# A change to a kernel

A Trainium2 kernel in Tile. Each change is traced through the code before it is run; then its result is given, and at the end why.

## The inputs

From the reference program:

~~~python
D_MODEL = 1024
BATCH = 1
SEQ = 1024
DEPTH = 2
GRID_W = 64
CTX_LEN = 256
HEAD_DIM = 64
NORM_EPS = 1e-6
ATT_HEADS = 4
ATT_KV_HEADS = 2
ATT_GROUP = ATT_HEADS // ATT_KV_HEADS
ATT_WIDTH = ATT_HEADS * HEAD_DIM
WINDOW = 128
ATT_BLOCK = 128
ROPE_BASE = 10000.0
SSD_HEADS = 6
SSD_HEAD_DIM = 64
SSD_GROUPS = 2
SSD_STATE = 128
SSD_CHUNK = 128
SSD_CONV_W = 5
SSD_D_INNER = SSD_HEADS * SSD_HEAD_DIM
SSD_CONV_CH = SSD_D_INNER + 2 * SSD_GROUPS * SSD_STATE
DN_HEADS = 6
DN_HEAD_K = 64
DN_HEAD_V = 64
DN_CHUNK = 64
DN_CONV_W = 5
DN_D_K = DN_HEADS * DN_HEAD_K
DN_D_V = DN_HEADS * DN_HEAD_V
DN_CONV_CH = 2 * DN_D_K + DN_D_V
D_MIX = ATT_WIDTH + SSD_D_INNER + DN_D_V
D_FF = 4 * D_MODEL
IN_SIZES = (ATT_WIDTH, ATT_KV_HEADS * HEAD_DIM, ATT_KV_HEADS * HEAD_DIM,
            SSD_CONV_CH, SSD_D_INNER, 2 * SSD_HEADS,
            DN_CONV_CH, DN_D_V, 2 * DN_HEADS, 2 * DN_HEADS)
D_IN = sum(IN_SIZES)
kernel_name = 'hymba_ssd_swa_gdn_prefix_dit'
~~~

The reference program's inputs, by name, type and shape:

~~~text
x: float32 [1, 1024, 1024]
c: float32 [1, 1024]
ctx: float32 [1, 256, 1024]
c_ctx: float32 [1024]
w_ada: float32 [2, 1024, 6144]
b_ada: float32 [2, 6144]
norm_g: float32 [2, 4, 1024]
w_in: float32 [2, 1024, 3364]
w_out: float32 [2, 1024, 1024]
attn_sink: float32 [2, 4]
ssd_conv_w: float32 [2, 896, 5]
ssd_conv_b: float32 [2, 896]
ssd_A_log: float32 [2, 2, 6]
ssd_dt_bias: float32 [2, 2, 6]
ssd_D: float32 [2, 6]
ssd_norm_g: float32 [2, 384]
dn_conv_w: float32 [2, 1152, 5]
dn_A_log: float32 [2, 2, 6]
dn_dt_bias: float32 [2, 2, 6]
dn_norm_g: float32 [2, 64]
w_mlp1: float32 [2, 1024, 4096]
w_mlp2: float32 [2, 4096, 1024]
~~~

## The kernel

This version passes the check below. Parts that the changes do not touch are left out, as marked.

~~~python
from contextlib import ExitStack
import numpy as np
import concourse.bass as bass
import concourse.tile as tile
from concourse import mybir
from concourse._compat import with_exitstack
F32 = mybir.dt.float32
F32R = mybir.dt.float32r
BF16 = mybir.dt.bfloat16
AF = mybir.ActivationFunctionType
ALU = mybir.AluOpType
AX = mybir.AxisListType
MULT, ADD, SUB, MAX = ALU.mult, ALU.add, ALU.subtract, ALU.max
D = 1024
LT = 1024
LC = 256
T = LT + LC
KB = D // 128
DEPTH = 2
DFF = 4 * D
EPS = 1e-6
NU = T // 128
CHUNKS = ((0, 256), (256, 512), (768, 512))
# ... lines 24 to 30 stand in the diff
UPOS = {u: (b, i) for b, us in enumerate(UB) for i, u in enumerate(us)}
def _consts():
    p = np.arange(128)[:, None]
    f = np.arange(128)[None, :]
    same = (p // 64) == (f // 64)
    c = {}
    c["ident"] = p == f
    c["ones"] = (p >= 0) & (f >= 0)
    c["uinc"] = p <= f
    c["linc"] = p >= f
    c["ustr"] = p < f
    c["lstr"] = p > f
    for n in ("uinc", "linc", "ustr", "lstr"):
# ... lines 44 to 67 left out
        ps = row if d < 32 else col
# ... lines 69 to 73 left out
def _fm(w, cols):
    w = w[:, :, cols]
    n = w.shape[2] // 128
    return np.ascontiguousarray(w.reshape(DEPTH, KB, 128, n, 128).transpose(0, 3, 2, 1, 4))
def _rows(v):
    return np.broadcast_to(v.reshape(DEPTH, 1, -1), (DEPTH, 128, int(np.prod(v.shape[1:]))))
def _prep(i):
# ... lines 81 to 91 left out
    a = np.arange
    win = f["w_in"]
    fm = np.concatenate([
        a(2188, 2572), a(1804, 2188), a(2572, 2956),
        a(512, 1408),
        a(0, 64), a(128, 192), a(64, 128), a(192, 256), a(256, 384),
        a(2956, 3340), a(1408, 1792), a(384, 512)])
    o["winf"] = _fm(win, fm)
    g = win[:, :, np.concatenate([a(1792, 1804), a(3340, 3364)])]
    o["wing"] = g.reshape(DEPTH, KB, 128, 36).transpose(0, 2, 1, 3)
    o["wout"] = _fm(f["w_out"], a(D))
    o["w1"] = _fm(f["w_mlp1"], a(DFF))
    o["w2"] = f["w_mlp2"].reshape(DEPTH, 8, 4, 128, KB, 128).transpose(0, 1, 4, 3, 2, 5)
    dcw = f["dn_conv_w"].reshape(DEPTH, 9, 128, 5)[:, [3, 4, 5, 0, 1, 2, 6, 7, 8]]
    cw = np.concatenate([dcw, f["ssd_conv_w"].reshape(DEPTH, 7, 128, 5)], axis=1)
    o["convw"] = cw.transpose(0, 2, 1, 3)
    o["convb"] = f["ssd_conv_b"].reshape(DEPTH, 7, 128).transpose(0, 2, 1)
    o["prm"] = np.concatenate([_rows(f[n]) for n in (
        "ssd_dt_bias", "dn_dt_bias", "ssd_A_log", "dn_A_log", "attn_sink", "ssd_D")], axis=2)
    o["sng"] = f["ssd_norm_g"].reshape(DEPTH, 3, 128).transpose(0, 2, 1)
    o["dng"] = np.concatenate([f["dn_norm_g"]] * 2, axis=1).reshape(DEPTH, 128, 1)
# ... lines 113 to 118 left out
def kernel_body(ctx: ExitStack, tc: tile.TileContext, a: dict, out: bass.AP, dbg=None):
    nc = tc.nc
    V, S, G, P = nc.vector, nc.scalar, nc.gpsimd, nc.tensor
    PSUM = bass.MemoryType.PSUM
    dram = ctx.enter_context(tc.tile_pool(name="dram", bufs=1, space=bass.MemoryType.DRAM))
    cp = ctx.enter_context(tc.tile_pool(name="cp", bufs=1))
    mp = ctx.enter_context(tc.tile_pool(name="mp", bufs=1))
# ... lines 126 to 128 left out
    C = {n: cst[:, i] for i, n in enumerate(CN[:NF])}
    identb = cp.tile([128, 128], BF16, name="identb")
    V.tensor_copy(out=identb, in_=C["ident"])
    CB, CR = {}, {}
    with tc.tile_pool(name="cs0", bufs=1) as c0:
        cs2 = c0.tile([128, len(CN) - NF, 128], F32, name="cs2")
        nc.sync.dma_start(out=cs2, in_=csrc[:, NF:])
        for i, n in enumerate(CN[NF:]):
# ... lines 137 to 140 left out
    mhalf = cp.tile([128, 6], F32, name="mhalf")
    V.memset(mhalf, -0.5)
    epst = cp.tile([128, 1], F32, name="epst")
    V.memset(epst, EPS)
    sc = cp.tile([128, KB, 32], F32, name="sc")
    nc.sync.dma_start(out=sc, in_=a["cv"])
    S.activation(out=sc, in_=sc, func=AF.Silu)
    wp = ctx.enter_context(tc.tile_pool(name="wp", bufs=3))
    def split_w(src, eng, b=128):
        n = src.shape[1]
        raw = wp.tile([128, 512], F32, tag="raw", name="raw")
        nc.sync.dma_start(out=raw[:, :n], in_=src)
        wh = wp.tile([128, 512], F32R, tag="wh", name="wh", bufs=2)
        wl = wp.tile([128, 512], F32R, tag="wl", name="wl", bufs=2)
        S.copy(out=wh[:, :n], in_=raw[:, :n])
        eng.tensor_tensor(out=wl[:, :n], in0=raw[:, :n], in1=wh[:, :n].bitcast(F32), op=SUB)
        return [w[:, :n].rearrange("p (a b) -> p a b", b=b) for w in (wh, wl)]
    def proj(src, pss, xs, eng):
        for g in range(2):
            wh, wl = split_w(src[:, 4 * g:4 * g + 4].rearrange("p a b -> p (a b)"), eng)
            for ci, ps in pss.items():
                n = CHUNKS[ci][1]
                for k in range(4):
                    for j, (w_, x_) in enumerate(((wh, xs[ci][0]), (wh, xs[ci][1]), (wl, xs[ci][0]))):
                        P.matmul(out=ps[:, :n], lhsT=w_[:, k], rhs=x_[:, 4 * g + k, :n],
# ... lines 166 to 173 left out
        V.tensor_scalar(out=ngt, in0=ngt, scalar1=-1.0, scalar2=None, op0=MULT)
        mods[l] = [mod, bt, ngt, {}, {}]
    def ada(l, g, ap_, pp, sbp=None):
        mod, bt, ngt, s1s, ggs = mods[l]
        ps = pp.tile([128, 512], F32, tag="aps", name="aps")
# ... lines 179 to 185 left out
        sb = sbp.tile([128, 512], F32, tag="t2", name="asb", bufs=4) if sbp else ap_.tile([128, 512], F32, tag="asb", name="asb", bufs=1)
        S.copy(out=sb, in_=ps)
# ... lines 188 to 196 left out
        if g in (0, 2):
            w_ = g // 2
            s1 = mp.tile([128, KB, 2], F32, tag=f"s1{w_}{l}", name=f"s1{w_}{l}")
# ... lines 200 to 212 left out
        S.activation(out=y[:, :n], in_=ps[:, :n], func=AF.Abs_reciprocal_sqrt, scale=scale, bias=epst)
        h = tile_("h")
        S.activation(out=h[:, :n], in_=y[:, :n], func=AF.Square, scale=float(np.sqrt(0.5 * scale)))
        V.scalar_tensor_tensor(out=h[:, :n], in0=ps[:, :n], scalar=EPS / scale, in1=h[:, :n], op0=ADD, op1=MULT)
        V.scalar_tensor_tensor(out=y[:, :n], in0=h[:, :n], scalar=1.5, in1=y[:, :n], op0=SUB, op1=MULT)
        return y
    def rstd_of(src, n, tile_, pp):
        accs = []
        for half in range(2):
            acc = tile_("acc")
            eng = V if half == 0 else G
# ... lines 224 to 229 left out
        ps = pp[0].tile([128, 512], F32, tag=pp[1], name="nps")
        V.tensor_tensor(out=accs[0][:, :n], in0=accs[0][:, :n], in1=accs[1][:, :n], op=ADD)
        P.matmul(out=ps[:, :n], lhsT=C["ones"], rhs=accs[0][:, :n], start=True, stop=True)
        return nrsqrt(ps, n, 1.0 / D, tile_)
    def prenorm(l, w, y, c, hi, lo, tile_, pp):
        n = y.shape[2]
        s1, sh = mods[l][3][w], mods[l][0][:, 24 * w:24 * w + 8]
# ... lines 237 to 248 left out
    def postnorm(l, w, y, c, hsrc, tile_, pp):
        n = y.shape[2]
        res = not isinstance(hsrc, bass.AP) or hsrc.shape[0] == 128
# ... lines 252 to 262 left out
    def mixer_params(l):
        t = mp.tile([128, 58], F32, tag="prm", name="prm")
# ... lines 265 to 269 left out
        sg = mp.tile([128, 3], F32, tag="sg", name="sg")
# ... lines 271 to 274 left out
        S.activation(out=ae, in_=t[:, 24:48], func=AF.Exp)
        sk8 = mp.tile([128, 4], F32, tag="sk8", name="sk8")
        V.tensor_scalar(out=sk8, in0=t[:, 48:52], scalar1=8.0, scalar2=None, op0=MULT)
        return dict(dtb=t[:, 0:24], ae=ae, sink=t[:, 48:52], sk8=sk8, Dp=t[:, 52:58], cw=cw, cb=cb, sg=sg, dg=dg)
    def gates(l, ap_, pool, prm):
        raw = ap_
        x = pool.tile([128, NU, 24], F32, name="gx")
        V.tensor_tensor(out=x, in0=raw[:, :, 0:24], in1=prm["dtb"].unsqueeze(1).to_broadcast([128, NU, 24]), op=ADD)
        e = pool.tile([128, NU, 24], F32, name="ge")
        S.activation(out=e, in_=x, func=AF.Abs)
        S.activation(out=e, in_=e, func=AF.Exp, scale=-1.0)
        z = pool.tile([128, NU, 24], F32, name="gz")
        V.tensor_scalar(out=z, in0=e, scalar1=2.0, scalar2=None, op0=ADD)
        V.reciprocal(out=z, in_=z)
        V.tensor_tensor(out=z, in0=z, in1=e, op=MULT)
        w = pool.tile([128, NU, 24], F32, name="gw")
        V.tensor_tensor(out=w, in0=z, in1=z, op=MULT)
        V.tensor_scalar(out=e, in0=w, scalar1=2.0 / 17, scalar2=None, op0=MULT)
        for k in (15, 13, 11, 9, 7, 5, 3):
            V.scalar_tensor_tensor(out=e, in0=e, scalar=2.0 / k, in1=w, op0=ADD, op1=MULT)
        V.scalar_tensor_tensor(out=e, in0=e, scalar=2.0, in1=z, op0=ADD, op1=MULT)
        sp = mp.tile([128, NU, 24], F32, tag="sp", name="sp")
        V.scalar_tensor_tensor(out=sp, in0=x, scalar=0.0, in1=e, op0=MAX, op1=ADD)
        ag = mp.tile([128, NU, 24], F32, tag="ag", name="ag")
        V.scalar_tensor_tensor(out=ag, in0=sp, scalar=-1.0, in1=prm["ae"].unsqueeze(1).to_broadcast([128, NU, 24]), op0=MULT, op1=MULT)
        beta = mp.tile([128, NU, 12], F32, tag="beta", name="beta")
        S.activation(out=beta, in_=raw[:, :, 24:36], func=AF.Sigmoid)
        return sp, ag, beta
    def in_proj(l, hl, prm, R, es):
        last = l == DEPTH - 1
        ip = es.enter_context(tc.tile_pool(name=f"ip{l}", bufs=2))
        i1 = es.enter_context(tc.tile_pool(name=f"i1{l}", bufs=1))
        pp = es.enter_context(tc.tile_pool(name=f"ipp{l}", bufs=3, space=PSUM))
# ... lines 308 to 315 left out
            pss = {ci: pp.tile([128, 512], F32, tag="ps", name="ps") for ci in cis}
            proj(a["winf"][l, bi], pss, hl, G)
            return [CHUNKS[ci] + (pss[ci],) for ci in cis]
        def pre_conv(bi, cis):
            pss = {ci: pp.tile([128, 512], F32, tag="ps", name="ps") for ci in cis}
            proj(a["winf"][l, bi], pss, hl, G)
            for ci in cis:
                t0, n = CHUNKS[ci]
# ... lines 324 to 367 left out
        def gate_cols(gs, cis):
            pss = {ci: pp.tile([128, 512], F32, tag="ps", name="ps") for ci in cis}
            wh, wl = split_w(a["wing"][l].rearrange("p a b -> p (a b)"), G, b=36)
            for ci, ps in pss.items():
                t0, n = CHUNKS[ci]
# ... lines 373 to 424 left out
        def rest():
            sr = R["ssd"]
# ... lines 427 to 480 left out
        def gate_z():
            for j in range(3):
# ... lines 483 to 485 left out
                t0 = LC if last else 0
                nc.sync.dma_start(out=R["zg"][j, :, t0:], in_=s[:, t0:])
        return first, open_rest, rest_v, rest, gate_z
    def gdn_setup(l, ag, beta, R, es, pp):
        gp1 = es.enter_context(tc.tile_pool(name=f"gp1{l}", bufs=1, side="right"))
# ... lines 491 to 493 left out
        V.tensor_copy(out=gh, in_=g)
        gl = gp1.tile([128, NU, 2, 6], F32, name="gl")
        V.tensor_tensor(out=gl, in0=g, in1=gh.bitcast(F32), op=SUB)
        def seg(lt, x):
            ps = pp.tile([128, 512], F32, tag="pq", name="seg")
            P.matmul(out=ps[:, :60], lhsT=lt, rhs=x, start=True, stop=True)
            return ps[:, :60].rearrange("p (u h) -> p u h", h=6)
# ... lines 501 to 523 left out
        ps = pp.tile([128, 512], F32, tag="pq", name="egT")
        P.transpose(out=ps[:120, :128], in_=egt.rearrange("p h d u -> p (h d u)"), identity=C["ident"])
        egs = gp1.tile([120, 128], F32, name="egs")
        S.copy(out=egs, in_=ps[:120, :128])
# ... lines 528 to 530 left out
    def gdn_local(l, parts, R, es):
        last = l == DEPTH - 1
        gh, gl, _, nbeta, _ = parts
        gp2 = es.enter_context(tc.tile_pool(name=f"gp2{l}", bufs=2, side="right"))
        pp = es.enter_context(tc.tile_pool(name=f"gpp{l}", bufs=4, space=PSUM, side="right"))
        bc = lambda x: x.unsqueeze(2).to_broadcast([128, 6, 64])
# ... lines 537 to 541 left out
        def prep(u, Ls):
            skip = last and u < 2
# ... lines 544 to 549 left out
            ams = []
            for d in range(2):
                for x in (gh.bitcast(F32), gl):
                    t = gp2.tile([128, 6, 64], F32R, tag="am", name="am", bufs=4)
# ... lines 554 to 556 left out
            for hh in range(2):
                ps = pp.tile([128, 512], F32, tag="pp", name="kk")
                kk = ps[:, :384].rearrange("p (h x) -> p h x", h=3)
                for h3 in range(3):
                    for c in range(2):
                        cs = slice(64 * c, 64 * c + 64)
# ... lines 563 to 567 left out
                ps = pp.tile([128, 512], F32, tag="pp", name="gD")
# ... lines 569 to 573 left out
            for d in range(2):
                E = gp2.tile([128, 6, 64], F32, tag="E", name="E")
# ... lines 576 to 594 left out
        def invert(b, Ls):
# ... lines 596 to 623 left out
            for d in range(2):
# ... lines 625 to 630 left out
                for n0 in (0, 15):
                    ps = pp.tile([128, 512], F32, tag="pp", name="gQ")
                    q_ = ps[:, :480].rearrange("p (n j) -> p n j", j=32)
                    for n in range(15):
                        for sa, sb in zip(sas[d], sbs[d]):
                            P.matmul(out=q_[sb, n], lhsT=L[sa, n0 + n, cb], rhs=Xr[sa, d, n0 + n], start=True, stop=True,
                                     tile_position=(sa.start, sb.start))
# ... lines 638 to 640 left out
                for n0 in (0, 15):
                    ps = pp.tile([128, 512], F32, tag="pp", name="gT")
                    q_ = ps[:, :480].rearrange("p (n j) -> p n j", j=32)
                    for n in range(15):
                        for sa, sb in zip(sas[d], sbs[d]):
                            P.matmul(out=q_[sa, n], lhsT=Q[sb, n0 + n], rhs=L[sb, n0 + n, cb], start=True, stop=True,
                                     tile_position=(sb.start, sa.start))
# ... lines 648 to 666 left out
    def rank(kind, i):
        tc.cur_priority = base[0] + PRI[kind][0] + i * PRI[kind][1]
    def gdn_scan(l, egl, R, prm, es):
        last = l == DEPTH - 1
        gp1 = es.enter_context(tc.tile_pool(name=f"gc1{l}", bufs=1, side="right"))
        gp2 = es.enter_context(tc.tile_pool(name=f"gc2{l}", bufs=2, side="right"))
        gpc = es.enter_context(tc.tile_pool(name=f"gpc{l}", bufs=1, space=PSUM, side="right"))
        oacc = gp1.tile([128, NU, 6, 64], F32, name="oacc")
        def finish(u):
# ... lines 676 to 688 left out
            nc.sync.dma_start(out=R["mix"][5:8, :, u * 128:u * 128 + 128].rearrange("j p t -> p j t"), in_=z)
# ... lines 690 to 694 left out
        for s in range(2 * NU):
            rank("c", s)
            cs_ = (s, rfirst(s))
            skip = last and s < 4
            end = s == 2 * NU - 1
            nr = 2 if skip else 4
            r = gp2.tile([128, 4, 6, 64], F32, tag="stp", name="stp")
            nc.sync.dma_start(out=r[:, :nr], in_=R["step"][s][:, :nr * 384].rearrange("p (a h i) -> p a h i", a=nr, h=6))
            W = gp2.tile([128, 2, 6, 64], F32, tag="sW", name="sW")
            v = gp2.tile([128, 6, 64], F32, tag="sv", name="sv")
            for d, (ch, cs) in enumerate(zip(cs_, halves)):
                src = R["gdn"][ch // 2][64 * (ch % 2):64 * (ch % 2) + 64]
                nc.sync.dma_start(out=v[cs].rearrange("p h i -> p (h i)"), in_=src[:, 1152:1536])
                if not end:
                    nc.sync.dma_start(out=W[halves[1 - d], d].rearrange("p h i -> p (h i)"), in_=src[:, 768 + 768 * d:1152 + 768 * d])
                    G.tensor_tensor(out=W[cs, d], in0=C["ident"][cs, cs].unsqueeze(1).to_broadcast([64, 6, 64]),
                                    in1=egl[cs, s].unsqueeze(2).to_broadcast([64, 6, 64]), op=MULT)
            vps = gpc.tile([128, 512], F32, tag="vps", name="vps")
            vp = vps[:, :384].rearrange("p (h v) -> p h v", h=6)
            for h in range(6):
                for d, cs in enumerate(halves):
                    P.matmul(out=vp[cs, h], lhsT=r[cs, 1, h], rhs=X[cs, d, h], start=True, stop=True)
            vd = gp2.tile([128, 6, 64], F32, tag="vd", name="vd", bufs=1)
            V.tensor_tensor(out=vd, in0=vp, in1=v, op=SUB)
            tps = gpc.tile([128, 512], F32, tag="vps", name="tps")
            tp_ = tps[:, :384].rearrange("p (h v) -> p h v", h=6)
            for h in range(6):
                for d, cs in enumerate(halves):
                    P.matmul(out=tp_[halves[1 - d], h], lhsT=r[cs, 0, h], rhs=vd[cs, h], start=True, stop=True,
                             tile_position=(64 * d, 64 - 64 * d))
            S.copy(out=X[halves[1], 0], in_=tp_[halves[1]])
            V.tensor_copy(out=X[halves[0], 1], in_=tp_[halves[0]])
            nX = None
            if not end:
                sps = gpc.tile([128, 512], F32, tag="vps", name="sps")
                sp_ = sps[:, :384].rearrange("p (h v) -> p h v", h=6)
                for h in range(6):
                    for d, cs in enumerate(halves):
                        P.matmul(out=sp_[cs, h], lhsT=W[:, d, h], rhs=X[:, d, h], start=True, stop=True, tile_position=(0, 64 * d))
                nX = new_x()
                S.copy(out=nX[halves[0], 0], in_=sp_[halves[0]])
                V.tensor_copy(out=nX[halves[1], 1], in_=sp_[halves[1]])
            if not skip:
                ops = gpc.tile([128, 512], F32, tag="ops", name="ops")
                op_ = ops[:, :384].rearrange("p (h v) -> p h v", h=6)
                for h in range(6):
                    for d, cs in enumerate(halves):
                        P.matmul(out=op_[cs, h], lhsT=r[:, 2 + d, h], rhs=X[:, d, h], start=True, stop=True, tile_position=(0, 64 * d))
                for d, (ch, cs) in enumerate(zip(cs_, halves)):
                    q = 64 * (ch % 2)
                    dst = oacc[q:q + 64, ch // 2]
                    if (ch < rfirst(ch)) == (d == 0):
                        S.copy(out=dst, in_=op_[cs])
                    else:
                        V.tensor_tensor(out=dst, in0=op_[cs], in1=dst, op=ADD)
            X = nX
            for u in range(2 if last else 0, NU):
                if max(2 * u + 1, rfirst(2 * u), rfirst(2 * u + 1)) == s:
                    finish(u)
    def ssd(l, sp, ag, R, prm, es):
        last = l == DEPTH - 1
        s1 = es.enter_context(tc.tile_pool(name=f"sd1{l}", bufs=1))
        s2 = es.enter_context(tc.tile_pool(name=f"sd2{l}", bufs=2))
        pp = es.enter_context(tc.tile_pool(name=f"spp{l}", bufs=3, space=PSUM))
        aw = ag[:, :, 0:12]
        dt = sp[:, :, 0:12].rearrange("p u (d h) -> p u d h", d=2)
        a4 = aw.rearrange("p u (d h) -> p u d h", d=2)
        def seg(mask, d):
# ... lines 763 to 789 stand in the diff
        def state(d, u, xt, btm):
            xw = s2.tile([128, 6, 64], F32, tag="s15", name="xw", bufs=10)
            G.tensor_tensor(out=xw, in0=xt, in1=bc(wst[:, d, u]), op=MULT)
            ps = pp.tile([128, 512], F32, tag="pp", name="sst")
# ... lines 794 to 887 stand in the diff
        pp = es.enter_context(tc.tile_pool(name=f"atp{l}", bufs=3, space=PSUM))
        a1 = es.enter_context(tc.tile_pool(name=f"at1{l}", bufs=1))
        kf = a1.tile([128, 3, T], F32, name="attk")
        nc.sync.dma_start(out=kf, in_=R["attk"])
# ... lines 892 to 898 stand in the diff
            q = q.bitcast(F32R)
            if u < 2:
                segs = [(0, 256)]
                vts = [0, 1]
                masks = []
            else:
                lo_, hi_ = max(2, u - 1), min(NU - 1, u + 1)
                segs = [(lo_ * 128, (hi_ + 1 - lo_) * 128), (0, 256)]
                vts = list(range(lo_, hi_ + 1)) + [0, 1]
                masks = ([(0, "amp")] if u > 2 else []) + ([((hi_ - lo_) * 128, "amn")] if u < NU - 1 else [])
            nb = len(segs)
            nk = sum(n for _, n in segs)
            Pms = []
            mx = a2.tile([128, 4, 2], F32, tag="amx", name="amx")
            sm = a2.tile([128, 4, 2], F32, tag="asm", name="asm")
            nm4 = a2.tile([128, 4], F32, tag="anm", name="anm")
            es4 = a2.tile([128, 4], F32, tag="aes", name="aes")
            for h in range(4):
# ... lines 917 to 919 left out
                for b, (s0, n) in enumerate(segs):
                    ps = pp.tile([128, 512], F32, tag="pp", name="asc")
                    pss.append(ps)
                    mk = masks if b == 0 else []
                    P.matmul(out=ps[:, :n], lhsT=q[:, h], rhs=kf[:, gq, s0:s0 + n], start=True, stop=False, skip_group_check=True)
                    P.matmul(out=ps[:, :n], lhsT=q[hs, h], rhs=kf[hs, 2, s0:s0 + n], start=False, stop=not mk, skip_group_check=True)
                    for c0, nm in mk:
                        P.matmul(out=ps[:, c0:c0 + 128], lhsT=identb, rhs=CB[nm], start=False, stop=True, skip_group_check=True)
                    V.tensor_reduce(out=mx[:, h, b:b + 1], in_=ps[:, :n], axis=AX.X, op=MAX)
                if nb == 2:
# ... lines 930 to 936 stand in the diff
                                 accum_out=sm[:, h, b:b + 1])
                    c0 += n
            V.tensor_tensor(out=es4, in0=prm["sink"], in1=nm4, op=ADD)
            S.activation(out=es4, in_=es4, func=AF.Exp)
# ... lines 941 to 946 stand in the diff
                else:
                    S.mul(out=Pms[h][:, :nk], in_=Pms[h][:, :nk], mul=es4[:, h:h + 1])
            ops = pp.tile([128, 512], F32, tag="pp", name="aop")
            nkb = nk // 128
            for s0 in range(0, nkb, 2):
                n = min(2, nkb - s0)
                PTs = []
                for g in range(2):
                    ps = pp.tile([128, 512], F32, tag="pp", name="apT")
                    PT = a2.tile([128, 2, 256], F32, tag="aPT", name="aPT", bufs=4)
                    for j in range(n):
                        for h in range(2):
                            o = (2 * j + h) * 128
                            P.transpose(out=ps[:, o:o + 128], in_=Pms[2 * g + h][:, (s0 + j) * 128:(s0 + j) * 128 + 128], identity=C["ident"])
                    S.copy(out=PT[:, :n], in_=ps[:, :n * 256].rearrange("p (j x) -> p j x", j=n))
                    PTs.append(PT)
                for j in range(n):
                    for g in range(2):
                        P.matmul(out=ops[64 * g:64 * g + 64, :256], lhsT=vt[:, vts[s0 + j], 64 * g:64 * g + 64], rhs=PTs[g][:, j],
                                 start=(s0 + j == 0), stop=(s0 + j == nkb - 1), tile_position=(0, 64 * g))
            m = a2.tile([128, 2, 128], F32, tag="amix", name="amix")
# ... lines 968 to 973 stand in the diff
        if l < DEPTH - 1:
            hd[l + 1] = dram.tile([KB, 128, T], F32, name=f"hl{l}")
    R = []
    for l in range(DEPTH):
        R.append(dict(
            gdn=dram.tile([NU, 128, 1920], F32, name=f"rg{l}"),
# ... lines 980 to 985 stand in the diff
            zg=dram.tile([3, 128, T], F32, name=f"rz{l}"),
            mix=dram.tile([KB, 128, T], F32, name=f"rm{l}")))
    HL = {}
    def hilo(ci):
        n = CHUNKS[ci][1]
        return [HL["p"].tile([128, KB, n], F32R, tag=f"t{n}", name=f"t{x}{n}", bufs=4 if n == 512 else 2) for x in "hl"]
    hls = ExitStack()
    HL["p"] = hls.enter_context(tc.tile_pool(name="hl0", bufs=1))
# ... lines 994 to 996 left out
    with tc.tile_pool(name="n0", bufs=2) as npool, tc.tile_pool(name="n0p", bufs=2, space=PSUM) as npp, \
            tc.tile_pool(name="adaw", bufs=5) as ap_, tc.tile_pool(name="adap", bufs=2, space=PSUM) as app:
        hs = {}
        nt = lambda nm: npool.tile([128, 512], F32, tag="na" if nm == "acc" else "nt", name="n" + nm, bufs=2 if nm == "acc" else 8)
        for ci, (t0, n) in enumerate(CHUNKS):
            h = npool.tile([128, KB, n], F32, tag=f"h{n}", name="h0", bufs=n // 256)
            nc.sync.dma_start(out=h, in_=a["hT"][:, :, t0:t0 + n].rearrange("k p t -> p k t"))
            hs[ci] = h
            rs = rstd_of(lambda b: h[:, b, :n], n, nt, (npp, "nps"))
            for b in range(KB):
                (G if b % 3 == 2 else V).tensor_tensor(out=h[:, b], in0=h[:, b], in1=rs[:, :n], op=MULT)
        ada(0, 0, ap_, app)
        s1, sh = mods[0][3][0], mods[0][0][:, 0:8]
        for ci, (t0, n) in enumerate(CHUNKS):
            ahl[ci] = hilo(ci)
            c = 1 if t0 < LC else 0
            for b in range(KB):
                h, hi = hs[ci][:, b], ahl[ci][0][:, b]
                S.activation(out=hi, in_=h, func=AF.Identity, scale=s1[:, b, c:c + 1], bias=sh[:, b, c:c + 1])
                V.tensor_scalar(out=h, in0=h, scalar1=s1[:, b, c:c + 1], scalar2=sh[:, b, c:c + 1], op0=MULT, op1=ADD)
                (G if b % 3 == 2 else V).tensor_tensor(out=ahl[ci][1][:, b], in0=h, in1=hi.bitcast(F32), op=SUB)
    for l in range(DEPTH):
        last = l == DEPTH - 1
        r = R[l]
        prm = mixer_params(l)
        es_scan = ExitStack()
        with ExitStack() as e2:
            first, open_rest, rest_v, rest, gate_z = in_proj(l, ahl, prm, r, e2)
            def extra(es_):
                ap_ = es_.enter_context(tc.tile_pool(name=f"adaw{l}", bufs=3))
                app = es_.enter_context(tc.tile_pool(name=f"adap{l}", bufs=1, space=PSUM))
                return lambda g_: ada(l, g_, ap_, app)
            with ExitStack() as e3:
                sp, ag, beta, parts = first(extra, lambda ag, beta, pp: gdn_setup(l, ag, beta, r, e3, pp))
# ... lines 1031 to 1036 left out
            rank("z", 0)
            gate_z()
            gdn_scan(l, parts[4], r, prm, es_scan)
        hls.close()
        with ExitStack() as e2:
            ssd(l, sp, ag, r, prm, e2)
            att(l, r, prm, e2)
            tc.cur_priority = base[0] + 10000
        es_scan.close()
        if dbg is not None:
            for k in ("mix",):
                if f"{k}{l}" in dbg:
                    nc.sync.dma_start(out=dbg[f"{k}{l}"][:, :, 256 * l:], in_=r[k][:, :, 256 * l:])
        hls = ExitStack()
        HL["p"] = hls.enter_context(tc.tile_pool(name=f"hl{l + 1}", bufs=1))
        mhl = {}
        passes = [[1], [2]] if last else [[1], [2, 0]]
        LOW = 40000
        with ExitStack() as es:
            hp = es.enter_context(tc.tile_pool(name=f"mh{l}", bufs=5))
            rp = es.enter_context(tc.tile_pool(name=f"mr{l}", bufs=2))
            yp = es.enter_context(tc.tile_pool(name=f"my{l}", bufs=1))
            pp = es.enter_context(tc.tile_pool(name=f"mpx{l}", bufs=3, space=PSUM))
            py = es.enter_context(tc.tile_pool(name=f"mpy{l}", bufs=3, space=PSUM))
            npps = [(es.enter_context(tc.tile_pool(name=f"mnp{l}", bufs=1, space=PSUM)), "nps")] * 2
            def scratch(pool, acc, n):
                return lambda nm: pool.tile([128, 256], F32, tag="na" if nm == "acc" else "nt", name="n" + nm,
                                            bufs=acc if nm == "acc" else n)
            nts = [scratch(rp, 3, 8)] * 2
            def new_y(ci):
                n = CHUNKS[ci][1]
                return yp.tile([128, KB, n], F32, tag=f"y{n}", name="y", bufs=n // 256)
            def load_mix(ci):
                t0, n = CHUNKS[ci]
                mh = hilo(ci)
                for k in (2, 3, 4, 5, 6, 7, 0, 1):
                    t = hpool.tile([128, 512], F32, tag="t2", name="mxr", bufs=3)
                    nc.sync.dma_start(out=t[:, :n], in_=r["mix"][k, :, t0:t0 + n])
                    S.copy(out=mh[0][:, k], in_=t[:, :n])
                    V.tensor_tensor(out=mh[1][:, k], in0=t[:, :n], in1=mh[0][:, k].bitcast(F32), op=SUB)
                return mh
            def aside(fn, low):
                p = tc.cur_priority
                if low:
                    tc.cur_priority = p + LOW
                fn()
                if low:
                    tc.cur_priority = p
            def subs(ci, fine):
                n = CHUNKS[ci][1]
                return [(ci, o, 256) for o in range(0, n, 256)] if fine else [(ci, 0, n)]
            def resid(src, t0, n, pool, tag):
                t = pool.tile([128, KB, n], F32, tag=tag, name="res", bufs=2 if tag == "y512" else 1)
                nc.sync.dma_start(out=t, in_=src[:, :, t0:t0 + n].rearrange("k p t -> p k t"))
                return t
            def norm_mid(sub, ys):
                ci, o, n = sub
                t0 = CHUNKS[ci][0] + o
                y, c = ys[ci][:, :, o:o + n], int(ci == 0)
                postnorm(l, 0, y, c, resid(hd[l], t0, n, hpool, "hts"), nts[0], npps[0])
                nc.sync.dma_start(out=hd[l, "m"][:, :, t0:t0 + n].rearrange("k p t -> p k t"), in_=y)
                prenorm(l, 1, y, c, *[x[:, :, o:o + n] for x in mhl[ci]], nts[0], npps[0])
            def norm_end(sub, ys, res):
                ci, o, n = sub
                nt, npp = nts[o // 256], npps[o // 256]
                t0 = CHUNKS[ci][0] + o
                y, c = ys[ci][:, :, o:o + n], int(ci == 0)
                postnorm(l, 1, y, c, res[ci][:, :, o:o + n] if ci in res else hd[l, "m"][:, :, t0:t0 + n], nt, npp)
                if last:
                    nc.sync.dma_start(out=out[:, :, t0 - LC:t0 - LC + n].rearrange("k p t -> p k t"), in_=y)
                else:
                    nc.sync.dma_start(out=hd[l + 1][:, :, t0:t0 + n].rearrange("k p t -> p k t"), in_=y)
                    prenorm(l + 1, 0, y, c, *[x[:, :, o:o + n] for x in ahl[ci]], nt, npp)
            ea = ExitStack()
            hpool = ea.enter_context(tc.tile_pool(name=f"mhtm{l}", bufs=1))
            mx = {ci: load_mix(ci) for ci in passes[0]}
            for pi, ps_ in enumerate(passes):
                ys = {ci: new_y(ci) for ci in ps_}
                for m in range(KB):
                    pss = {ci: pp.tile([128, 512], F32, tag="pu", name="po") for ci in ps_}
                    proj(a["wout"][l, m], pss, mx, V)
                    for ci in ps_:
                        n = CHUNKS[ci][1]
                        S.copy(out=ys[ci][:, m], in_=pss[ci][:, :n])
# ... lines 1121 to 1128 left out
            ea.close()
            hpool = None
            if not last:
                ap_ = ea.enter_context(tc.tile_pool(name=f"adawm{l}", bufs=2))
                app = es.enter_context(tc.tile_pool(name=f"adapm{l}", bufs=1, space=PSUM))
            for pi, ps_ in enumerate(passes):
                ys = {ci: new_y(ci) for ci in ps_}
                hid = {}
                def up(blk):
                    pss = {ci: pp.tile([128, 512], F32, tag="pu", name="pu") for ci in ps_}
                    proj(a["w1"][l, blk], pss, mhl, V)
                    for ci in ps_:
# ... lines 1141 to 1145 left out
                        hh = hp.tile([128, n], F32R, tag=f"hh{n}", name="hh")
                        hl = hp.tile([128, n], F32R, tag=f"hl{n}", name="hl")
                        S.copy(out=hh, in_=rl[:, :n])
                        V.tensor_tensor(out=hl, in0=rl[:, :n], in1=hh.bitcast(F32), op=SUB)
                        hid[blk, ci] = (hh, hl)
                def down(g, parts, eng=V):
                    for m in range(KB):
                        wh, wl = split_w(a["w2"][l, g, m].rearrange("p k f -> p (k f)"), eng)
                        for ci, o, n in parts:
                            ps = py.tile([128, 512], F32, tag="pd", name="pd")
                            i = 0
                            for k in range(4):
                                hh, hl = hid[4 * g + k, ci]
# ... lines 1159 to 1179 left out
                def end(ys=ys, ps_=ps_, pi=pi):
                    res = {2: resid(hd[l, "m"], *CHUNKS[2], yp, "y512")} if pi == 1 else {}
# ... lines 1182 to 1184 left out
                if pi == 0:
# ... lines 1186 to 1188 left out
                    if last:
                        app = es.enter_context(tc.tile_pool(name=f"adapm{l}", bufs=1, space=PSUM))
# ... lines 1191 to 1215 left out
~~~

## The check

Each version is built for the chip and then run in the instruction-level simulator with its race detector on. The run must end, and the outputs must be finite and agree with the reference within bounds. A version can fail by a data race, a semaphore race, a deadlock, NaN or inf, wrong values, a read of memory that it has not written, or a refusal by the build. The simulator fills memory that was never written with NaN and refuses most reads of bytes that still belong to an earlier tile. Tile gives a tile its slot at its first write; tiles of one tag take their slots in the order in which the code first writes them, while other ready work may be reordered; a deadlock over slots is found when the kernel is built.

## Change 1, to the kernel above

~~~diff
--- before.py
+++ after.py
@@ -24,7 +24,7 @@
 REV = [1, 0] + list(range(9, 1, -1))
 ORD = (list(range(NU)), REV)
 NEG = -1.0e30
-PRI = dict(z=(6000, 0), r=(0, 100), s=(3000, 100), c=(1500, 150), a=(0, 200))
+PRI = dict(z=(0, 0), r=(1000, 100), s=(2000, 100), c=(0, 100), a=(500, 100))
 CN = ("ident", "ones", "uinc", "linc", "ustr", "lstr", "uinc64", "linc64", "perm", "tri", "ustr64", "lstr64", "pair", "neg", "amp", "amn")
 NF = 10
 UB = ((0, 1, 2, 9, 3), (8, 4, 7, 5, 6))
@@ -763,27 +763,21 @@
             ps = pp.tile([128, 512], F32, tag="pp", name="sseg")
             P.matmul(out=ps[:, :60], lhsT=C[mask], rhs=a4[:, :, d], start=True, stop=True)
             return ps[:, :60].rearrange("p (u h) -> p u h", h=6)
+        cum = s1.tile([128, 2, NU, 6], F32, name="cum")
         ea = s1.tile([128, 2, NU, 6], F32, name="ea")
         wst = s1.tile([128, 2, NU, 6], F32, name="wst")
         dec = s1.tile([128, 2, NU, 6], F32, name="dec")
         for d in range(2):
-            S.activation(out=ea[:, d], in_=seg(("uinc", "linc")[d], d), func=AF.Exp)
+            S.copy(out=cum[:, d], in_=seg(("uinc", "linc")[d], d))
+            S.activation(out=ea[:, d], in_=cum[:, d], func=AF.Exp)
             S.activation(out=wst[:, d], in_=seg(("lstr", "ustr")[d], d), func=AF.Exp)
             V.tensor_tensor(out=wst[:, d], in0=wst[:, d], in1=dt[:, :, d], op=MULT)
             S.activation(out=dec[:, d], in_=seg("ones", d), func=AF.Exp)
-        ahl_ = []
-        for nm in ("sah", "sal"):
-            t = s1.tile([128, NU, 2, 6], F32R, name=nm)
-            if not ahl_:
-                V.tensor_copy(out=t, in_=a4)
-            else:
-                V.tensor_tensor(out=t, in0=a4, in1=ahl_[0].bitcast(F32), op=SUB)
-            ahl_.append(t)
-        mr = []
-        for nm in ("lstr", "ustr"):
-            t = s1.tile([128, 128], F32R, name="r" + nm)
-            V.tensor_copy(out=t, in_=C[nm])
-            mr.append(t)
+        ps = pp.tile([128, 512], F32, tag="pp", name="cumT")
+        P.transpose(out=ps[:120, :128], in_=cum.rearrange("p d u h -> p (d u h)"), identity=C["ident"])
+        cs = s1.tile([120, 128], F32, name="cumr")
+        S.copy(out=cs, in_=ps[:120, :128])
+        nc.sync.dma_start(out=R["cum"], in_=cs)
         bc = lambda x: x.unsqueeze(2).to_broadcast([128, 6, 64])
         Hr = s1.tile([128, NU, 6, 64], F32, name="Hr")
         V.memset(Hr[:, 1], 0.0)
@@ -794,94 +788,113 @@
             for g_ in range(2):
                 P.matmul(out=ps[:, g_ * 192:g_ * 192 + 192], lhsT=btm[:, g_], rhs=xw[:, 3 * g_:3 * g_ + 3], start=True, stop=True)
             return ps[:, :384].rearrange("p (h v) -> p h v", h=6)
-        for o, u in enumerate(REV[:-1]):
+        def reverse_step(o):
+            u, nu = REV[o], REV[o + 1]
             rank("r", o)
-            nu = REV[o + 1]
-            r = s2.tile([128, 640], F32, tag="sr", name="sr1")
+            r = s2.tile([128, 640], F32, tag="sr1", name="sr1")
             nc.sync.dma_start(out=r, in_=R["ssd"][u][:, 0:640])
             st = state(1, u, r[:, 0:384].rearrange("p (h v) -> p h v", h=6), r[:, 384:640].rearrange("p (g n) -> p g n", g=2))
             t = s2.tile([128, 6, 64], F32, tag="s15", name="std", bufs=10)
             G.tensor_tensor(out=t, in0=Hr[:, u], in1=bc(dec[:, 1, u]), op=MULT)
             V.tensor_tensor(out=Hr[:, nu], in0=st, in1=t, op=ADD)
+        def off(d, u, cfm, H):
+            ps = pp.tile([128, 512], F32, tag="pp", name="sof")
+            for g_ in range(2):
+                P.matmul(out=ps[:, g_ * 192:g_ * 192 + 192], lhsT=cfm[:, g_], rhs=H[:, 3 * g_:3 * g_ + 3], start=True, stop=True)
+            yo = s2.tile([128, 6, 64], F32, tag="s15", name="syo", bufs=10)
+            V.tensor_tensor(out=yo, in0=ps[:, :384].rearrange("p (h v) -> p h v", h=6), in1=bc(ea[:, d, u]), op=MULT)
+            return yo
         ssq = s1.tile([128, NU, 2], F32, name="ssq")
         Hf = s2.tile([128, 6, 64], F32, tag="Hf", name="Hf")
         V.memset(Hf, 0.0)
-        for u in range(NU):
+        held = {0: Hf}
+        def front(u):
             rank("s", u)
+            Hf = held.pop(u)
             skip = last and u < 2
-            nrec = 640 if skip else 1536
-            r = s2.tile([128, 1536], F32, tag="sr", name="sr")
+            nrec = 640 if skip else 1152
+            r = s2.tile([128, 1152], F32, tag="sr", name="sr", bufs=3)
             nc.sync.dma_start(out=r[:, :nrec], in_=R["ssd"][u][:, 0:nrec])
             xt = r[:, 0:384].rearrange("p (h v) -> p h v", h=6)
             btm = r[:, 384:640].rearrange("p (g n) -> p g n", g=2)
+            res = None
             if not skip:
                 bfm = r[:, 640:896].rearrange("p (g n) -> p g n", g=2)
                 cfm = r[:, 896:1152].rearrange("p (g n) -> p g n", g=2)
+                crow = s2.tile([128, 2, 6, 128], F32, tag="crow", name="crow")
+                for d in range(2):
+                    nc.gpsimd.dma_start(out=crow[:, d], in_=R["cum"].rearrange("(d u h) i -> d u h i", d=2, u=NU)[d, u].partition_broadcast(128))
                 ps = pp.tile([128, 512], F32, tag="pp", name="sG")
                 for g_ in range(2):
                     P.matmul(out=ps[:, g_ * 128:g_ * 128 + 128], lhsT=bfm[:, g_], rhs=cfm[:, g_], start=True, stop=True)
                 Gm = []
                 for mk in ("uinc", "linc"):
-                    gm = s2.tile([128, 2, 128], F32, tag="gm", name="gm" + mk, bufs=3)
+                    gm = s2.tile([128, 2, 128], F32, tag="gm", name="gm" + mk, bufs=2)
                     V.tensor_tensor(out=gm, in0=ps[:, :256].rearrange("p (g i) -> p g i", g=2),
                                     in1=C[mk].unsqueeze(1).to_broadcast([128, 2, 128]), op=MULT)
                     Gm.append(gm)
-                ams = []
-                for d, mk in ((0, "uinc"), (1, "linc")):
-                    for x, eng in zip(ahl_, (G, V)):
-                        am = s2.tile([128, 6, 128], F32R, tag="sam", name="sam", bufs=4)
-                        eng.tensor_tensor(out=am, in0=x.bitcast(F32)[:, u, d].unsqueeze(2).to_broadcast([128, 6, 128]),
-                                          in1=C[mk].unsqueeze(1).to_broadcast([128, 6, 128]), op=MULT)
-                        ams.append((mr[d], am))
-                E = s2.tile([128, 6, 128], F32, tag="sE", name="sE")
-                for hh in range(2):
-                    ps = pp.tile([128, 512], F32, tag="pp", name="sD")
-                    for j, (m_, am) in enumerate(ams):
-                        P.matmul(out=ps[:, :384], lhsT=m_, rhs=am[:, 3 * hh:3 * hh + 3], start=(j == 0), stop=(j == 3))
-                    S.activation(out=E[:, 3 * hh:3 * hh + 3], in_=ps[:, :384].rearrange("p (h i) -> p h i", h=3), func=AF.Exp)
-                yps = pp.tile([128, 512], F32, tag="pp", name="sy")
+                yo = off(0, u, cfm, Hf)
+                E = s2.tile([128, 6, 128], F32, tag="sE", name="sE", bufs=1)
+                G.tensor_tensor(out=E, in0=crow[:, 1], in1=cum[:, 1, u].unsqueeze(2).to_broadcast([128, 6, 128]), op=SUB)
+                for h in range(6):
+                    V.scalar_tensor_tensor(out=E[:, h], in0=crow[:, 0, h], scalar=cum[:, 0, u, h:h + 1], in1=E[:, h], op0=SUB, op1=ALU.min)
+                S.activation(out=E, in_=E, func=AF.Exp)
                 M = s2.tile([128, 6, 128], F32, tag="sM", name="sM")
                 G.tensor_tensor(out=M.rearrange("p (g h) i -> p g h i", g=2), in0=Gm[0].unsqueeze(2).to_broadcast([128, 2, 3, 128]),
                                 in1=dt[:, u, 0].rearrange("p (g h) -> p g h", g=2).unsqueeze(3).to_broadcast([128, 2, 3, 128]), op=MULT)
                 for h in range(6):
                     V.scalar_tensor_tensor(out=M[:, h], in0=Gm[1][:, h // 3], scalar=dt[:, u, 1, h:h + 1], in1=M[:, h], op0=MULT, op1=ADD)
                 V.tensor_tensor(out=M, in0=M, in1=E, op=MULT)
-                for h in range(6):
-                    for k in (0, 64):
-                        P.matmul(out=yps[k:k + 64, h * 64:h * 64 + 64], lhsT=M[:, h, k:k + 64], rhs=xt[:, h], start=True, stop=True,
-                                 tile_position=(0, k))
-                y = s2.tile([128, 6, 64], F32, tag="s15", name="sy", bufs=10)
-                G.tensor_tensor(out=y, in0=xt, in1=bc(prm["Dp"]), op=MULT)
-                V.tensor_tensor(out=y, in0=y, in1=yps[:, :384].rearrange("p (h v) -> p h v", h=6), op=ADD)
-                for d, H in ((0, Hf), (1, Hr[:, u])):
-                    ps = pp.tile([128, 512], F32, tag="pp", name="sof")
-                    for g_ in range(2):
-                        P.matmul(out=ps[:, g_ * 192:g_ * 192 + 192], lhsT=cfm[:, g_], rhs=H[:, 3 * g_:3 * g_ + 3], start=True, stop=True)
-                    yo = s2.tile([128, 6, 64], F32, tag="s15", name="syo", bufs=10)
-                    V.tensor_tensor(out=yo, in0=ps[:, :384].rearrange("p (h v) -> p h v", h=6), in1=bc(ea[:, d, u]), op=MULT)
-                    G.tensor_tensor(out=y, in0=y, in1=yo, op=ADD)
-                gy = s2.tile([128, 2, 192], F32, tag="s15", name="gy", bufs=10)
-                V.tensor_tensor(out=gy.rearrange("p g x -> p (g x)"), in0=y.rearrange("p h v -> p (h v)"), in1=r[:, 1152:1536], op=MULT)
-                for g_ in range(2):
-                    jk = s2.tile([128, 192], F32, tag="sjk", name="sjk", bufs=1)
-                    S.activation(out=jk, in_=gy[:, g_], func=AF.Square, accum_out=ssq[:, u, g_:g_ + 1])
-                G.tensor_scalar(out=ssq[:, u], in0=ssq[:, u], scalar1=1.0 / 192, scalar2=EPS, op0=MULT, op1=ADD)
-                G.tensor_tensor(out=ssq[:, u], in0=ssq[:, u], in1=mhalf[:, 0:2], op=ALU.pow)
-                for g_ in range(2):
-                    V.tensor_scalar(out=gy[:, g_], in0=gy[:, g_], scalar1=ssq[:, u, g_:g_ + 1], scalar2=None, op0=MULT)
-                ps = pp.tile([128, 512], F32, tag="pp", name="syT")
-                for j in range(3):
-                    P.transpose(out=ps[:, j * 128:j * 128 + 128], in_=gy.rearrange("p g x -> p (g x)")[:, j * 128:j * 128 + 128], identity=C["ident"])
-                m = s2.tile([128, 3, 128], F32, tag="s15", name="smx", bufs=10)
-                V.tensor_tensor(out=m, in0=ps[:, :384].rearrange("p (j t) -> p j t", j=3), in1=prm["sg"].unsqueeze(2).to_broadcast([128, 3, 128]), op=MULT)
-                nc.sync.dma_start(out=R["mix"][2:5, :, u * 128:u * 128 + 128].rearrange("j p t -> p j t"), in_=m)
+                res = (xt, cfm, yo, M)
             if u < NU - 1:
                 st = state(0, u, xt, btm)
                 t = s2.tile([128, 6, 64], F32, tag="s15", name="std", bufs=10)
                 G.tensor_tensor(out=t, in0=Hf, in1=bc(dec[:, 0, u]), op=MULT)
                 nH = s2.tile([128, 6, 64], F32, tag="Hf", name="Hf")
                 V.tensor_tensor(out=nH, in0=st, in1=t, op=ADD)
-                Hf = nH
+                held[u + 1] = nH
+            return res
+        def back(u, parts_):
+            rank("s", u)
+            xt, cfm, yo, M = parts_
+            z = s2.tile([128, 384], F32, tag="s15", name="sz", bufs=10)
+            nc.sync.dma_start(out=z, in_=R["ssd"][u][:, 1152:1536])
+            yr = off(1, u, cfm, Hr[:, u])
+            y = s2.tile([128, 6, 64], F32, tag="s15", name="sy", bufs=10)
+            G.tensor_tensor(out=y, in0=xt, in1=bc(prm["Dp"]), op=MULT)
+            for x in (yo, yr):
+                G.tensor_tensor(out=y, in0=y, in1=x, op=ADD)
+            yps = pp.tile([128, 512], F32, tag="pp", name="sy")
+            for h in range(6):
+                for k in (0, 64):
+                    P.matmul(out=yps[k:k + 64, h * 64:h * 64 + 64], lhsT=M[:, h, k:k + 64], rhs=xt[:, h], start=True, stop=True,
+                             tile_position=(0, k))
+            V.tensor_tensor(out=y, in0=y, in1=yps[:, :384].rearrange("p (h v) -> p h v", h=6), op=ADD)
+            gy = s2.tile([128, 2, 192], F32, tag="s15", name="gy", bufs=10)
+            V.tensor_tensor(out=gy.rearrange("p g x -> p (g x)"), in0=y.rearrange("p h v -> p (h v)"), in1=z, op=MULT)
+            for g_ in range(2):
+                jk = s2.tile([128, 192], F32, tag="sjk", name="sjk", bufs=1)
+                S.activation(out=jk, in_=gy[:, g_], func=AF.Square, accum_out=ssq[:, u, g_:g_ + 1])
+            G.tensor_scalar(out=ssq[:, u], in0=ssq[:, u], scalar1=1.0 / 192, scalar2=EPS, op0=MULT, op1=ADD)
+            G.tensor_tensor(out=ssq[:, u], in0=ssq[:, u], in1=mhalf[:, 0:2], op=ALU.pow)
+            for g_ in range(2):
+                V.tensor_scalar(out=gy[:, g_], in0=gy[:, g_], scalar1=ssq[:, u, g_:g_ + 1], scalar2=None, op0=MULT)
+            ps = pp.tile([128, 512], F32, tag="pp", name="syT")
+            for j in range(3):
+                P.transpose(out=ps[:, j * 128:j * 128 + 128], in_=gy.rearrange("p g x -> p (g x)")[:, j * 128:j * 128 + 128], identity=C["ident"])
+            m = s2.tile([128, 3, 128], F32, tag="s15", name="smx", bufs=10)
+            V.tensor_tensor(out=m, in0=ps[:, :384].rearrange("p (j t) -> p j t", j=3), in1=prm["sg"].unsqueeze(2).to_broadcast([128, 3, 128]), op=MULT)
+            nc.sync.dma_start(out=R["mix"][2:5, :, u * 128:u * 128 + 128].rearrange("j p t -> p j t"), in_=m)
+        behind = []
+        for u in range(NU):
+            for o in range(3 * u, min(3 * u + 3, NU - 1)):
+                reverse_step(o)
+            behind.append((u, front(u)))
+            if len(behind) > 1:
+                i, x = behind.pop(0)
+                if x:
+                    back(i, x)
+        back(*behind[0])
     def att(l, R, prm, es):
         last = l == DEPTH - 1
         a2 = es.enter_context(tc.tile_pool(name=f"at2{l}", bufs=2))
@@ -892,7 +905,7 @@
         kf = kf.bitcast(F32R)
         vt = a1.tile([128, NU, 128], F32, name="attv")
         nc.sync.dma_start(out=vt, in_=R["attv"])
-        for u in range(2 if last else 0, NU):
+        def front(u):
             rank("a", u)
             q = a2.tile([128, 4, 128], F32, tag="aq", name="aq")
             nc.sync.dma_start(out=q, in_=R["attq"][u])
@@ -930,7 +943,7 @@
                     V.tensor_tensor(out=mx[:, h, 0:1], in0=mx[:, h, 0:1], in1=mx[:, h, 1:2], op=MAX)
                 V.tensor_scalar(out=nm4[:, h:h + 1], in0=mx[:, h, 0:1], scalar1=prm["sk8"][:, h:h + 1], scalar2=-0.125, op0=MAX, op1=MULT)
                 c0 = 0
-                Pm = a2.tile([128, 640], F32, tag="aP", name="aP", bufs=5)
+                Pm = a2.tile([128, 640], F32, tag="aP", name="aP", bufs=7)
                 Pms.append(Pm)
                 for b, (_, n) in enumerate(segs):
                     S.activation(out=Pm[:, c0:c0 + n], in_=pss[b][:, :n], func=AF.Exp, scale=0.125, bias=nm4[:, h:h + 1],
@@ -941,6 +954,10 @@
             for b in range(nb):
                 V.tensor_tensor(out=es4, in0=es4, in1=sm[:, :, b], op=ADD)
             V.reciprocal(out=es4, in_=es4)
+            return Pms, es4, nk, vts
+        def back(u, parts_):
+            rank("a", u)
+            Pms, es4, nk, vts = parts_
             for h in range(4):
                 if h % 2:
                     V.tensor_scalar(out=Pms[h][:, :nk], in0=Pms[h][:, :nk], scalar1=es4[:, h:h + 1], scalar2=None, op0=MULT)
@@ -968,6 +985,12 @@
             S.copy(out=m, in_=ops[:, :256].rearrange("p (h t) -> p h t", h=2))
             for g in range(2):
                 nc.sync.dma_start(out=R["mix"][g].rearrange("(h d) t -> d h t", h=2)[:, :, u * 128:u * 128 + 128], in_=m[64 * g:64 * g + 64])
+        behind = []
+        for u in range(2 if last else 0, NU):
+            behind.append((u, front(u)))
+            if len(behind) > 1:
+                back(*behind.pop(0))
+        back(*behind[0])
     hd = {0: a["hT"]}
     for l in range(2):
         hd[l, "m"] = dram.tile([KB, 128, T], F32, name=f"hm{l}")
@@ -980,6 +1003,7 @@
             step=dram.tile([2 * NU, 128, 1920], F32, name=f"rt{l}"),
             egr=dram.tile([2 * NU, 2, 6, 64], F32, name=f"re{l}"),
             ssd=dram.tile([NU, 128, 1536], F32, name=f"rs{l}"),
+            cum=dram.tile([2 * NU * 6, 128], F32, name=f"rc{l}"),
             attq=dram.tile([NU, 128, 4, 128], F32, name=f"rq{l}"),
             attk=dram.tile([128, 3, T], F32, name=f"rk{l}"),
             attv=dram.tile([128, NU, 128], F32, name=f"rv{l}"),
~~~

### Trace

1. The hunks, in order.
   - `PRI` gets new numbers for z, r, s, c and a.
   - `ssd` adds `cum`, a transpose into tag `pp` (`cumT`), tile `cumr` and a store to `R["cum"]`. It drops `sah`, `sal`, `rlstr` and `rustr`.
   - The reverse loop becomes `reverse_step(o)` with its own tag `sr1`. `off` is new.
   - The forward loop becomes `front`/`back`: `sr` 1152 wide with bufs 3, new `crow`, `gm` bufs 2, `sE` bufs 1, `sam` gone, z reloaded into `s15`, and a driver lagging by one.
   - `att` is split the same way, with tag `aP` going from 5 to 7 bufs.
   - `R` gains `cum`, `[120, 128]` in DRAM.

2. Does `E` keep its meaning? The old matmuls gave the sum of `a` over p<k<=i (forward) plus the sum over i<=k<p (reverse). The new code forms `crow[:, 1] - cum[:, 1]`, then `op0=SUB, op1=ALU.min` with `crow[:, 0] - cum[:, 0]`. `ag` is sp times -1 times exp, so a<=0. For i>p the forward difference is <=0 and the reverse one >=0, so min picks the forward. For i<p it picks the reverse, and at i=p both are 0. The exponent is never positive, so nothing overflows.

3. Are the `cum` bytes in order? `cum` is `[128, 2, 10, 6]`, and `(d u h)` gives 120 columns. The transpose writes `ps[:120, :128]`, 512 B in one bank. The store fills all 120 rows. The read `[d, u]` takes 6 rows of 128 broadcast to 128 partitions, matching `crow[:, d]`. `R["cum"]` is a Tile DRAM tile, so the read waits on the store. The GpSimd ops touch only SBUF (`crow`, `cum`, `E`), and `yps` is still added on V.

4. Is `Hr[:, u]` written before `back(u)`? REV is 1,0,9,8,...,2.
   - Trip u=0 runs o=0..2 and writes Hr[0], Hr[9], Hr[8].
   - Trip u=1 runs o=3..5 (Hr[7], Hr[6], Hr[5]), then `back(0)` reads Hr[0].
   - Trip u=2 runs o=6..8 (Hr[4], Hr[3], Hr[2]), then `back(1)` reads the memset Hr[1].
   - From u=3 the range is empty, and `back(2)` finds Hr[2] written.
   - The last `back(*behind[0])` handles u=9. In the last layer `if x` skips the None of u=0 and u=1.

5. Slots in `ssd`. `sr` holds r(u) until `back(u)`, with r(u+1) beside it: 2 of 3. `sM` holds M(u) and M(u+1), and M(u+2) is written after `back(u)` in code: 2 of 2. `Hf` needs 2. `gm` needs 2, both consumed before the next front. In `s15` the long-lived tiles are the two `yo`. The others between them (`xw`, `std`) drain with no need of `back`, so 10 slots suffice. `pp` tiles here are each evacuated by ops whose other operands come earlier in code order. No cycle appears.

6. Space. Constants change by 992-1984 = -992. `sr` is +1536, `sr1` +5120, `crow` +6144, `gm` -1024, `sam` -12288, `sE` -3072 and `aP` +5120. The net is +544 B per partition. The pool total cannot be formed from the printed lines, and the growth is small. PSUM is unchanged: 3 + 3 + 2 banks.

7. `att`: how many `aP` tiles are live? `front(u)` makes four `Pm` tiles, and `back(u)` reads all four. The driver writes `front(u+1)` before `back(u)`, so eight are wanted and `bufs=7`. The eighth `Pm` (head 3 of `front(u+1)`) must wait until one of u's tiles is released. Can `back(u)` run ahead of that write? Its data do not depend on `front(u+1)`, and other ready work may be reordered, so the count alone settles nothing. The shared tag `pp` with bufs 3 has to be followed.

8. Who holds `pp` at that point? Head 3 of `front(u+1)` writes one `asc` tile per segment before its exp. That exp, `S.activation(out=Pm[:, c0:c0 + n], in_=pss[b]...`, is the last reader of each and also the writer of the eighth `Pm`. So these `asc` tiles stay held. Tiles of one tag are first written in code order, so they take their slots before any `apT` or `aop` of `back(u)`.

9. First trips in layer 0. With u=0 behind and `front(1)` ahead, nb=1, so head 3 holds one `pp` slot. `back(0)` has nk=256 and nkb=2, thus a single `s0` trip. Both `apT` tiles are filled and copied out, u=0's `Pm` tiles are finished, and the eighth exp proceeds. With `front(2)` ahead of `back(1)`, nb=2, so head 3 holds two slots. The third serves the `apT` of g=0, then that of g=1. Again nkb=2 and all `Pm` reads finish. This trip also closes.

10. Trip `front(3)` ahead of `back(2)`. For u=2, lo_=2 and hi_=3, so nk=256+256=512 and nkb=4, and `s0` runs 0 and 2. u=2 holds four `aP` slots and heads 0..2 of u=3 hold three: seven. Head 3 of u=3 has nb=2, so two `asc` tiles sit in `pp`, waiting for an `aP` slot. One `pp` slot is left.
    - `s0`=0: `apT` g=0 is transposed and copied, then g=1 likewise.
    - Next the matmuls into `ops` make its first write, though its `tile()` call stands earlier. `ops` takes the third slot and keeps it until `S.copy(out=m, in_=ops...)` after the last `s0`.
    - `s0`=2: the next `apT` needs a `pp` slot. The holders are asc, asc and ops.

11. Can any holder let go? `ops` needs the `s0`=2 matmuls, which need these transposes. The `asc` tiles need the exp into the eighth `Pm`. That needs a u=2 `Pm` released, and every one of those is still to be read by the `s0`=2 transposes (`Pms[2 * g + h][:, (s0 + j) * 128:...]`). The cycle is closed. The `ssd` and scan pools are separate and lend nothing, and priorities cannot break it because the order within tag `pp` is fixed.

12. Remaining place: names in `att`'s `back`. `Pms, es4, nk, vts` are returned, and `aes` with 2 bufs covers two live tiles. Nothing there comes earlier.

13. Weighing. The arithmetic and the `ssd` pipeline hold up. The fault is seven `aP` slots for two overlapping groups of four, combined with three `pp` slots, met at `front(3)`/`back(2)` of layer 0. It is met on any schedule that keeps tag order, so the forecast is a slot deadlock found while the kernel is built.

Verdict before the run: it deadlocks (chance of passing: 4 in 100).

### Result

The version deadlocked.

~~~text
DeadlockException: Deadlock detected!
Tile prm_18978 (needed by I-18979, InstDMACopy from kernel.py::265) is waiting for a slot of tag 'prm' (without tag= or offset=, a tile's tag is its name) of pool 'mp' (bufs=1); all of that tag's slots are held by prm_460.
Tile wh_9443 (needed by I-9445, InstTensorCopy from kernel.py::155) is waiting for a slot of tag 'wh' (without tag= or offset=, a tile's tag is its name) of pool 'wp' (bufs=2); all of that tag's slots are held by wh_9337, wh_9355.
Tile raw_9497 (needed by I-9498, InstDMACopy from kernel.py::152) is waiting for a slot of tag 'raw' (without tag= or offset=, a tile's tag is its name) of pool 'wp' (bufs=3); all of that tag's slots are held by raw_9441, raw_9459, raw_9479.
Tile aq_8713 (needed by I-8714, InstDMACopy from kernel.py::911) is waiting for a slot of tag 'aq' (without tag= or offset=, a tile's tag is its name) of pool 'at20' (bufs=2); all of that tag's slots are held by aq_8457, aq_8585.
Tile aP_8404 (needed by I-8405, InstActivation from kernel.py::949) is waiting for a slot of tag 'aP' (without tag= or offset=, a tile's tag is its name) of pool 'at20' (bufs=7); all of that tag's slots are held by aP_8264, aP_8278, aP_8292, aP_8306, aP_8359, aP_8374, aP_8389.
Tile apT_8435 (needed by I-8437, InstMatmult from kernel.py::977) is waiting for a slot of tag 'pp' of pool 'atp0' (bufs=3); all of that tag's slots are held by aop_8416, asc_8392, asc_8398.
Tile res_9831 (needed by I-9832, InstDMACopy from kernel.py::1114) is waiting for a slot of tag 'hts' of pool 'mhtm0' (bufs=1); all of that tag's slots are held by res_9708.
Tile mxr_9313 (needed by I-9314, InstDMACopy from kernel.py::1098) is waiting for a slot of tag 't2' of pool 'mhtm0' (bufs=3); all of that tag's slots are held by mxr_9301, mxr_9305, mxr_9309.
If the tiles on a line above must be live at the same time, raise bufs= for their tag or give some of them another tag.
  line 1236, in kernel: build(nc, aps, out)
[cut]
~~~

## Trying a fix

Steps 7 to 11 found it: aP_8404, the eighth `Pm`, finds the seven `aP` slots held (four of u=2, three of u=3); asc_8392, asc_8398 and aop_8416 hold `pp` against apT_8435. Two overlapping groups need eight `aP` slots; the PSUM tags have no spare bank.

~~~diff
--- before.py
+++ after.py
@@ -792,5 +792,5 @@
             u, nu = REV[o], REV[o + 1]
             rank("r", o)
-            r = s2.tile([128, 640], F32, tag="sr1", name="sr1")
+            r = s2.tile([128, 640], F32, tag="sr1", name="sr1", bufs=1)
             nc.sync.dma_start(out=r, in_=R["ssd"][u][:, 0:640])
             st = state(1, u, r[:, 0:384].rearrange("p (h v) -> p h v", h=6), r[:, 384:640].rearrange("p (g n) -> p g n", g=2))
@@ -944,5 +944,5 @@
                 V.tensor_scalar(out=nm4[:, h:h + 1], in0=mx[:, h, 0:1], scalar1=prm["sk8"][:, h:h + 1], scalar2=-0.125, op0=MAX, op1=MULT)
                 c0 = 0
-                Pm = a2.tile([128, 640], F32, tag="aP", name="aP", bufs=7)
+                Pm = a2.tile([128, 640], F32, tag="aP", name="aP", bufs=8)
                 Pms.append(Pm)
                 for b, (_, n) in enumerate(segs):
~~~

With eight `aP` slots, `front(u+1)` waits only for `back(u-1)`, which stands earlier in the code, so its `asc` tiles drain. The extra slot costs 2560 B, and the single `sr1` slot returns 2560 B; each reverse load then waits only for the preceding step's reads. The total stays 544 B above the old kernel in tight SBUF. That total and the never-run values of the new `E` are the remaining risks. Chance of passing: 80 in 100.

The patched version passed the check.

The run confirms that eight `aP` slots break the cycle. This cures the fault without added order in `att`; it was not run on a chip. The single `sr1` slot gives up overlap between reverse loads, and no run shows it was needed. "544 B above" is false: the total is 6688 B. "waits only for `back(u-1)`" holds for the `Pm` slots; other inputs and slots also gate. Likewise the reverse load's "waits only" holds for its `sr1` slot; the load also needs the stores to `R["ssd"]`. "tight SBUF" guessed at left-out lines.

## Why change 1 failed

The rule that decides the case comes from the message and the stated slot order: a tag hands out slots in the order of first writes, and a slot stays held until its tile's last use. In the code of the earlier kernel every use of a block's `Pms` stands before the next block's first head, so `bufs=5` sufficed and no `asc` tile waited on work written after it.

On a chip. The build stops while the instructions are being ordered, so no program exists and nothing reaches a chip.

The trace in hindsight. The forecast of the trace was right and by the real cause, in steps 7 to 11.

Step 6 is false. It says "`crow` +6144", but one tile is 2*6*128*4 = 6144 bytes and `s2` has bufs=2, so it adds 12288. Its "net is +544 B" should be +6688 B per partition. The slip does not touch the verdict, and the patched version, with the same total, fits.

Step 5 is incomplete where it names only `xw` and `std` between the two `yo` tiles. From u=1 on, the `s15` tiles of `back(u-1)` are first written there too. The work that releases them is written before the second `yo`, so the conclusion of the step holds.

The first result settles that reordering does not free a slot for the eighth `Pm`. It left the data checks of steps 2 to 4 untested; the patched version ran through them and passed, which agrees with them.

To carry over. When a loop is split so that the next block's front is written before this block's back, count the tiles of every shared tag over both blocks. Where a tag is short, follow which other slots the waiting write keeps held, and ask whether the work that would free a slot needs one of them. Do this for each kind of trip that holds or needs a different number of slots; here the first trip that closes the cycle is the one whose `s0` loop runs twice.
